# A change to a kernel

A Trainium2 kernel in raw Bass. Each change is traced through the code before it is run; then its result is given, and at the end why.

## The inputs

From the reference program:

~~~python
D_MODEL = 1024
BATCH = 1
SEQ = 512
DEPTH = 1
EPS = 1e-6
NEG = -1e30
A_HEADS = 8
A_KV_HEADS = 2
A_HEAD_DIM = 64
WINDOW = 128
BLOCK = 128
N_BUCKETS = 32
MAX_DISTANCE = 128
B_HEADS = 8
Q_LORA = 384
KV_LORA = 256
NOPE_DIM = 64
ROPE_DIM = 32
V_DIM = 64
ROPE_THETA = 10000.0
A_WIDTH = A_HEADS * A_HEAD_DIM
B_WIDTH = B_HEADS * V_DIM
MIX_WIDTH = A_WIDTH + B_WIDTH
IN_SPLITS = (A_WIDTH, A_KV_HEADS * A_HEAD_DIM, A_KV_HEADS * A_HEAD_DIM, Q_LORA, KV_LORA, ROPE_DIM)
IN_WIDTH = sum(IN_SPLITS)
N_EXPERTS = 16
EXPERT_FF = 1024
CAPACITY_FACTOR = 2
GRID_W = 64
CTX_LEN = 256
N_MIXERS = 2
A_HEADS_2 = 4
A_DK = 128
A_DV = 256
N_DIR = 2
CHUNK = 64
D_FF = 2816
A_PROJ = 2 * A_HEADS_2 * A_DK + A_HEADS_2 * A_DV + D_MODEL + 2 * N_DIR * A_HEADS_2
N_A = sum(1 for i in range(DEPTH) if i % N_MIXERS == 0)
N_B = DEPTH - N_A
_drawn_inputs = setup_inputs
def setup_inputs(seed=0):
    out = dict(first_inputs(seed))
    for name, value in second_inputs(seed + 1).items():
        if name != "x":
            out[name + "_2"] = value
    return out
def setup_inputs(seed=0):
    import zlib
    import numpy as np
    out = dict(_drawn_inputs(seed))
    spreads = {}
    factors = {'a_sink': 8.0,
     'b_mod_2': 3.183,
     'g_mix_2': 3.853,
     'g_ffn_2': 5.35,
     'a_head_gain_2': 8.0,
     'f_b_conv_2': 8.0}
    for name, (base, spread) in spreads.items():
        noise = np.random.default_rng([zlib.crc32(name.encode()), seed]).standard_normal(out[name].shape)
        drawn = base * np.exp(spread * noise) if base else spread * noise
        out[name] = __import__('jax').numpy.asarray(drawn.astype(out[name].dtype))
    for name, factor in factors.items():
        out[name] = (out[name] * factor).astype(out[name].dtype)
    return out
~~~

## The kernel

This version passes the check below. Parts that the changes do not touch are left out, as marked.

~~~python
from contextlib import ExitStack
import math
import numpy as np
import concourse.bass as bass
from concourse import mybir
F32 = mybir.dt.float32
F32R = mybir.dt.float32r
ALU = mybir.AluOpType
ACT = mybir.ActivationFunctionType
AX = mybir.AxisListType
P = 128
S = 512
D = 1024
NT = S // P
KD = D // P
HALF = 512
AH, AKV, AD = 8, 2, 64
CQ, CKV, ROPE, NOPE, VD = 384, 256, 32, 64, 64
BH, BW = 8, 96
# ... lines 20 to 22 left out
NEXP, CAP, PAIRS = 16, 64, 8
# ... lines 24 to 27 left out
CTXN = 256
NCT = CTXN // P
# ... lines 30 to 33 left out
SLOT = 2048
RINGN = 14
NCHUNK = 24 * PAIRS
RING = 0
# ... lines 38 to 40 left out
T16 = 33280
Z = 37376
QKV = 43136
SPARE = 51328
WORDS = 53190
SHARED = {
    "pe_front": "pe_ln1 pe_vec pe_bvec pe_vec2 pe_xT pe_z pe_T",
# ... lines 48 to 54 stand in the diff
    "pe_mlstm": "pe_cb pe_Ms pe_Mt pe_Mo pe_yT pe_w2",
    "pe_ffn": "pe_hF pe_up pe_dn",
    "act_stats": "ssq1 rs1s sqBq sqBk st2s sqA sqG rO2 ssq2 rs2s ssq3 rs3s rsAs rsMs ssq4 rs4s ssq5 rs5s",
# ... lines 58 to 60 left out
    "act_router": "h2T_a h2hi lge affT",
# ... lines 62 to 68 left out
    "dve_window": "As negA esA0 Aden Arec Ap ptA_d sumA",
    "dve_latent": "qb_d kv_d kr0 krr_t krr qkn qrr_t qk mc gcols sumG gate_row ql_b kl_b negB Brec Bp",
# ... lines 71 to 78 stand in the diff
SEM_OF = {step: name for name, steps in SHARED.items() for step in steps.split()}
class Marks:
# ... lines 81 to 88 left out
    def inc(self, name, key=0, by=1):
        shared = SEM_OF.get(name, name)
        self.count[shared] = self.count.get(shared, 0) + by
        self.here[name, key] = self.count[shared]
        return self.sem(name), by
    def at(self, name, key=0):
        return self.sem(name), self.value(name, key)
# ... lines 96 to 100 left out
def constants():
    ident = np.eye(P, dtype=np.float32)
# ... lines 103 to 117 left out
    return np.ascontiguousarray(np.concatenate([ident, slot, slotc, *rot], axis=1)), \
        np.ascontiguousarray(np.concatenate([hot, outside], axis=1))
C_LN1, C_CQ, C_CKV, C_OA, C_OB, C_GMIX, C_GFFN, C_BMOD, C_C, C_CC = 0, 8, 11, 13, 17, 21, 29, 37, 85, 93
# ... lines 121 to 126 stand in the diff
        M = Marks(nc, ctx, known)
        inc, at = M.inc, M.at
        base = -(-nc.sbuf_base // 32) * 32
        SB = ctx.enter_context(nc.sbuf_tensor("sb", [P, WORDS], F32))
        def place(name, off, n, dtype):
            return nc.alloc_sbuf_tensor_at(name, [P, n], dtype, offset=base + 4 * off)
        R_LOW = place("r_low", 0, 12288, F32R)
        R_MID = place("r_mid", 12288, 12288, F32R)
# ... lines 135 to 139 left out
        PS = ctx.enter_context(nc.psum_tensor("ps", [P, 8 * HALF], F32))
        def sb(off, *shape):
            n = int(np.prod(shape))
            v = SB[:, off:off + n]
            if len(shape) == 2:
                return v.rearrange("p (a b) -> p a b", a=shape[0])
            if len(shape) == 3:
                return v.rearrange("p (a b c) -> p a b c", a=shape[0], b=shape[1])
            return v
        def view(v, *shape):
            return v.rearrange("p (a b) -> p a b", a=shape[0])
        def bank(b, n=HALF):
            return PS[:, b * HALF:b * HALF + n]
# ... lines 153 to 157 left out
        ident, slot_row, slot_col, cosT, sinT = small(P), small(CAP), small(1), small(4, 16), small(4, 16)
# ... lines 159 to 168 left out
        ssq, rs = small(16), small(16)
# ... lines 170 to 173 left out
        mc = small(2, 48)
        gs1, gs2, gsc = small(8), small(8), small(8)
# ... lines 176 to 179 left out
        wg = view(place("gate_weights", where[0], KD * 16, F32)[:, :], KD)
        where[0] += KD * 16
        sm4 = small(8)
        aff = small(NT, 16)
# ... lines 184 to 209 left out
        bias = sb(QKV + 4096, AH, 384)
# ... lines 211 to 233 left out
        SLOT_AT = [RING + SLOT * n for n in range(12)] + [T16, T16 + SLOT]
# ... lines 235 to 242 left out
        yehi = place("r_yehi", YEHI, D, F32R)
        yelo = place("r_yelo", YE, D, F32R)
# ... lines 245 to 247 left out
        GT = place("r_gt", SPARE, S, F32R)
        sil = sb(SPARE + 512, S)
        onehot = view(place("r_onehot", SPARE + 1024, NT * P, F32R)[:, :], NT)
# ... lines 251 to 257 stand in the diff
        cn_hi = place("r_cnh", QKV + 6912, ALLN, F32R)[0:36, :]
        cn_lo = place("r_cnl", QKV + 6144, ALLN, F32R)[0:36, :]
        ident_r = place("r_id", QKV + 7680, 40, F32R)[0:36, :]
        gates = sb(Z, 5, ALLN)
        osig = sb(Z, NT, D)
        xs = sb(T16, NT, D)
        ym = sb(T16, NT, D)
# ... lines 265 to 280 left out
        PROJ = [("k", 0), ("k", 1), ("q", 0), ("q", 1)] + [("v", j) for j in range(4)] + [("o", j) for j in range(4)]
# ... lines 282 to 287 left out
        def proj_end(n):
            kind, j = PROJ[n]
            return {"k": ("pe_kc", 2 * j + 1), "q": ("pe_ql", 2 * j + 1), "v": ("pe_v", (j, 5)), "o": ("pe_o", (j, 3))}[kind]
# ... lines 291 to 298 stand in the diff
        wo2_raw = [RAW[:, i * 4096:(i + 1) * 4096] for i in range(2)]
# ... lines 300 to 302 left out
        PIECES = [("up", j) for j in range(6)] + [("down", j) for j in range(3)] \
# ... lines 304 to 311 left out
        def piece_end(q):
            kind, j = PIECES[q]
# ... lines 314 to 325 left out
        bank_of = {}
        EXPERT_ORDER = [("g", 0), ("u", 0), ("g", 1), ("u", 1), ("y", 0), ("y", 1)]
        @block.tensor
        def _(pe):
# ... lines 330 to 336 left out
            def nb(key, *freed_by, banks=8):
                b = turn[0] % banks
                turn[0] += 1
                bank_of[key] = claim(b, *freed_by)
                return b
# ... lines 342 to 349 left out
            for t in range(NT):
                pe.wait_ge(*at(f"x_in{t}"))
                half, odd = divmod(t, 2)
                for k in range(KD):
# ... lines 354 to 356 left out
                    tr = pe.transpose(bank(b)[:, (k % 2) * 256 + odd * P:(k % 2) * 256 + (odd + 1) * P],
# ... lines 358 to 387 left out
            for j in range(10):
                freed = ("qT_" + "da"[j % 2], j) if j < 4 else ("kz", 3) if j == 4 else ("cT", j - 5)
                b = nb(("T", j), freed)
                for t in range(NT):
# ... lines 392 to 396 left out
                    tr = pe.transpose(bank(b)[:, t * P:(t + 1) * P], src, ident)
# ... lines 398 to 428 left out
            for b in range(8):
# ... lines 430 to 436 left out
                for i in range(4):
                    x = nb(("At", b, i), ("ptA_" + "da"[i % 2], (b, i)), banks=5)
                    pe.wait_ge(*at("Ap", (b, i)))
                    for kk in range(nk):
                        tr = pe.transpose(bank(x)[:, kk * P:(kk + 1) * P], pA[:, 4 * (b % 2) + i, kk * P:(kk + 1) * P], ident)
# ... lines 442 to 471 left out
            def turn_mod():
                for r in range(3):
                    x = nb(("mc", r), ("mc", r))
                    pe.wait_ge(*at("modrow", r))
                    for q in range(4):
                        tr = pe.transpose(bank(x)[:, q * P:(q + 1) * P], modrow[:, r, q * P:(q + 1) * P], ident)
                    tr.then_inc(*inc("pe_mc", r))
            def b_heads(h, banks=8):
                for j, src in enumerate((qb, kb)):
                    x = nb(("bT", h, j), (("ql_b", "kl_b")[j], h), banks=banks)
                    for t in range(NT):
                        tr = pe.transpose(PS[0:BW, x * HALF + t * P:x * HALF + (t + 1) * P], src[:, t, h * BW:(h + 1) * BW], ident)
# ... lines 484 to 516 left out
            for u in range(32):
# ... lines 518 to 521 left out
                for kk in range(NT):
                    tr = pe.transpose(bank(x)[:, kk * P:(kk + 1) * P], pB[u % 4][:, kk * P:(kk + 1) * P], ident)
# ... lines 524 to 533 left out
            def out_product(t, part):
                for hf in range(2):
                    x = nb(("wo", t, part, hf), ("x1", (t, part, hf)), banks=7)
                    for k in range(4 * part, 4 * part + 4):
# ... lines 538 to 543 stand in the diff
                    pe.wait_ge(*at("h2", (t, kh)))
                    for k in range(4):
                        tr = pe.transpose(bank(x)[:, k * P:(k + 1) * P], h2[:, t, (4 * kh + k) * P:(4 * kh + k + 1) * P], ident)
                    tr.then_inc(*inc("pe_h2T", (t, kh)))
            def logits(t):
                pe.wait_ge(*at("h2T_d", t))
                pe.wait_ge(*at("h2T_a", t))
                for k in range(KD):
                    mm = pe.matmul(PS[:, 7 * HALF + 16 * t:7 * HALF + 16 * (t + 1)], h2T[:, t % 2, k, :], wr[:, k, :],
                                   start=(k == 0), stop=(k == KD - 1))
                mm.then_inc(*inc("pe_lg", t))
# ... lines 555 to 560 stand in the diff
                    pe.wait_ge(*at("oTb", 7))
# ... lines 562 to 565 left out
                out_product(t, 1)
                if t:
# ... lines 568 to 578 stand in the diff
                tr = pe.transpose(bank(x)[:, t * 16:(t + 1) * 16], posr.bitcast(F32)[:, t * P:(t + 1) * P], ident[0:16, 0:16])
            tr.then_inc(*inc("pe_posT"))
# ... lines 581 to 596 left out
            def turn_xe(i):
                pe.wait_ge(*at("x_xe_d", i))
                pe.wait_ge(*at("x_xe_a", i))
                for j in range(2):
                    claim(6 + j, ("x_xT_" + "da"[j], i))
                    for q in range(4):
                        c, odd = divmod(4 * j + q, 2)
                        tr = pe.transpose(bank(6 + j)[:, q * P:(q + 1) * P], xe[:, 256 * c + odd:256 * (c + 1):2], ident)
                    tr.then_inc(*inc("x_pe_xT", (i, j)))
            def turn_act(i, e):
                claim(3, ("x_aT", (i, e)))
                pe.wait_ge(*at("x_act", (i, e)))
                for fb in range(4):
                    c, odd = divmod(fb, 2)
                    tr = pe.transpose(bank(3)[:, fb * P:(fb + 1) * P], act[:, 256 * c + odd:256 * (c + 1):2], ident)
# ... lines 612 to 676 left out
            for t in range(NT):
                pe.wait_ge(*at("xs", t))
                if t == NT - 1:
                    pe.wait_ge(*at("xn_a"))
                for k in range(KD):
                    x = nb(("hT", k), ("hT", k)) if t == 0 else bank_of["hT", k]
                    tr = pe.transpose(bank(x)[:, t * P:(t + 1) * P], xn[:, t, k * P:(k + 1) * P], ident)
                    if t == NT - 1:
# ... lines 685 to 696 stand in the diff
                row = ident_r[:, 32 * d + h:32 * d + h + 1].broadcast_to([36, P])
                for part in (cn_hi, cn_lo):
                    pe.matmul(PS[:, 6 * HALF + 256:7 * HALF], row, part[:, 0:CTXN], start=(part is cn_hi), stop=(part is cn_lo))
                for part in (cn_hi, cn_lo):
                    mm = pe.matmul(bank(7), row, part[:, CTXN:ALLN], start=(part is cn_hi), stop=(part is cn_lo))
                mm.then_inc(*inc("pe_cb", (h, d)))
            for m_, (kind, j) in enumerate(PROJ):
                pe.wait_ge(*at("plo", m_))
                w_h, w_l = view(p_hi(m_), KD), view(p_lo(m_), KD)
                if kind in "kq":
                    for (hi, lo, n), name in ((lat, kind + "l"), (con, "kc"))[0:2 if kind == "k" else 1]:
                        if m_ == 0 and name == "kc":
                            gate_rows(*con, "gc", "hcT_h", ("hcT_l", "hcT_l"))
                        for h in (2 * j, 2 * j + 1):
                            c = slice(h % 2 * P, (h % 2 + 1) * P)
                            x = nb((name, h), (name, h))
                            for k in range(KD):
# ... lines 714 to 720 stand in the diff
                        c = slice(t * P, (t + 1) * P)
                        mm = split_product(bank(x, 256), hi[k][:, c], lo[k][:, c], w_h[:, k, :], w_l[:, k, :], k == 0, k == KD - 1)
                    mm.then_inc(*inc("pe_" + kind, (j, tt)))
                if (kind, j) == ("o", 2):
# ... lines 725 to 727 left out
                if (kind, j) == ("v", 3):
                    x = nb("mcol", ("mcol", 0), ("floor", 0))
                    pe.wait_ge(*at("Mn", "last"))
                    for n in range(NT):
                        for i in range(2):
                            tr = pe.transpose(bank(x)[:, (2 * n + i) * 36:(2 * n + i + 1) * 36], Mn[0:36, i, n * P:(n + 1) * P],
                                              ident[0:36, 0:36])
                    tr.then_inc(*inc("pe_mcol"))
            def m_scores(u):
# ... lines 737 to 741 left out
                pe.matmul(bank(b + 1), qTm[:, h, n * P:(n + 1) * P], kTm[:, h, CTXN:ALLN], start=True, stop=True).then_inc(*inc("pe_Ms", u))
            def m_values(u):
# ... lines 744 to 748 left out
                for j in range(6):
                    mm = pe.matmul(bank(x, MDV), ptM[:, u % 2, j * P:(j + 1) * P], vm[:, j, h * MDV:(h + 1) * MDV],
                                   start=(j == 0), stop=(j == 5))
                mm.then_inc(*inc("pe_Mo", u))
# ... lines 753 to 758 stand in the diff
            m_scores(1)
            for u in range(16):
# ... lines 761 to 769 left out
                for j in range(6):
                    tr = pe.transpose(bank(4 + j // 3)[:, (j % 3) * P:(j % 3 + 1) * P], dw[u % 3][:, 0, j * P:(j + 1) * P], ident)
# ... lines 772 to 778 left out
            for k in range(KD):
                pe.wait_ge(*at("yn", int(k >= 6)))
                x = nb(("yT", k), ("yT_l", k))
                for t in range(NT):
                    tr = pe.transpose(bank(x)[:, t * P:(t + 1) * P], ym[:, t, k * P:(k + 1) * P], ident)
# ... lines 784 to 812 left out
            for t in range(NT):
                pe.wait_ge(*at("xf", t))
                for k in range(KD):
                    x = nb(("hF", k), ("hF_d", k)) if t == 0 else bank_of["hF", k]
                    tr = pe.transpose(bank(x)[:, t * P:(t + 1) * P], xs[:, t, k * P:(k + 1) * P], ident)
# ... lines 818 to 872 left out
        def _(eng):
            act_ = nc.scalar.activation
            def copy(o, i_, scale=1.0, bias=0.0):
                return act_(o, i_, ACT.Identity, bias=bias, scale=scale)
# ... lines 877 to 953 left out
            for n in range(4):
                g, e = divmod(n, 2)
                copy(kz[64 * e:64 * e + 64, g, :], bank(bank_of["T", 4])[64 * g:64 * g + 64, :],
                     scale=col2[64 * g:64 * g + 64, C_AK:C_AK + 1]).then_inc(*inc("kz", n))
# ... lines 958 to 966 left out
            for b in range(8):
# ... lines 968 to 981 left out
                for e in range(2):
                    a = copy(oT[:, 2 * g + e, n * P:(n + 1) * P], bank(bank_of["Ao", b])[:, e * P:(e + 1) * P],
                             scale=col1[:, C_OA + 2 * g + e:C_OA + 2 * g + e + 1])
# ... lines 985 to 1015 left out
            def b_exp(u):
# ... lines 1017 to 1019 left out
                act_(pB[u % 4], bank(bank_of["Bs", u]), ACT.Exp, bias=negB[:, u:u + 1],
                     accum_out=sumB[:, u:u + 1]).then_inc(*inc("Be", u))
            def b_out(g):
# ... lines 1023 to 1027 left out
                copy(oT[:, 4 + g // 2, g % 2 * 256:(g % 2 + 1) * 256], bank(bank_of["Bo", g], 256),
                     scale=col1[:, C_OB + g // 2:C_OB + g // 2 + 1]).then_inc(*inc("oTb", g))
# ... lines 1030 to 1051 left out
            act_(rO, rO, ACT.Sqrt).then_inc(*inc("rO2"))
            def h2_evac(t):
                eng.wait_ge(*at("pe_h2T", (t, 1)))
                if t >= 2:
                    eng.wait_ge(*at("pe_lg", t - 2))
# ... lines 1057 to 1075 stand in the diff
            def x_cols(i):
                eng.wait_ge(*at("x_pe_xT", (i, 1)))
                copy(xeT[:, 4:8, :], bank(7).rearrange("p (k q) -> p k q", k=4)).then_inc(*inc("x_xT_a", i))
            def y_rows(i, e):
                eng.wait_ge(*at("x_used", 24 * i + 16 + 4 * e + 3))
                b = 1 + e
                copy(ye[64 * e:64 * e + 64, 0:HALF], PS[0:64, b * HALF:(b + 1) * HALF]).then_inc(*inc("x_ye_a", (i, e)))
            x_rows(0)
            x_cols(0)
            for i in range(PAIRS):
# ... lines 1086 to 1103 left out
                copy(yehi[:, :], ye, scale=gcol[:, i % 2:i % 2 + 1]).then_inc(*inc("x_yhi", i))
# ... lines 1105 to 1108 left out
                copy(p_hi(n), p_raw(n)).then_inc(*inc("phi", n))
            round_proj(0)
# ... lines 1111 to 1141 stand in the diff
                    eng.wait_ge(*at("pe_cb", (h, d)))
                    copy(cb[h % 2][:, d, :], PS[:, 6 * HALF + 256:8 * HALF]).then_inc(*inc("cb", (h, d)))
# ... lines 1144 to 1160 left out
            for n, (kind, j) in enumerate(PROJ):
                if n + 2 < len(PROJ):
                    round_proj(n + 2)
                if kind == "k":
                    for h in (2 * j, 2 * j + 1):
                        eng.wait_ge(*at("pe_kl", h))
                        copy(kTm[:, h, CTXN:ALLN], bank(bank_of["kl", h]), scale=MDK ** -0.5).then_inc(*inc("kl", h))
                    for h in (2 * j, 2 * j + 1):
                        eng.wait_ge(*at("pe_kc", h))
                        copy(kTm[:, h, 0:CTXN], bank(bank_of["kc", h], CTXN), scale=MDK ** -0.5).then_inc(*inc("kc", h))
                if n == 0:
                    eng.wait_ge(*at("gabs"))
                    act_(gates[0:36, 2, :], gates[0:36, 2, :], ACT.Exp, scale=-1.0).then_inc(*inc("gexp"))
# ... lines 1174 to 1180 stand in the diff
                    eng.wait_ge(*at("pe_mcol"))
                    cols = bank(bank_of["mcol"], 288).rearrange("p (n j r) -> p n j r", j=2, r=36)
                    for d in range(2):
                        a = act_(floor[:, :, d, :], cols[:, :, 1, 32 * d:32 * d + 4], ACT.Exp, scale=-1.0)
                    a.then_inc(*inc("floor"))
                    eng.wait_ge(*at("cn", "last"))
                    copy(ident_r[:, 0:36], ident[0:36, 0:36])
                    copy(cn_hi, cn[0:36, :]).then_inc(*inc("cnh"))
                if kind == "o":
                    for t in range(NT):
                        eng.wait_ge(*at("pe_o", (j, t)))
# ... lines 1192 to 1261 left out
            for q, (kind, j) in enumerate(PIECES):
# ... lines 1263 to 1266 left out
                for f in (2 * j, 2 * j + 1) if kind == "up" else ():
# ... lines 1268 to 1272 left out
                    copy(conv[:, f % 3, :], bank(bank_of["gate", f]), scale=col2[:, C_CONV + NF + f:C_CONV + NF + f + 1],
                         bias=col2[:, C_BCONV + f:C_BCONV + f + 1]).then_inc(*inc("cv1", f))
# ... lines 1275 to 1285 left out
        def _(eng):
            ve = nc.vector
            def mean_eps(o, i_, n):
                return ve.tensor_scalar(o, i_, 1.0 / n, EPS, ALU.mult, ALU.add)
# ... lines 1290 to 1498 left out
            for t in range(NT):
                c = slice(4 + t, 5 + t)
                for part in range(2):
                    for hf in range(2):
                        o = x_res[:, t, hf * HALF:(hf + 1) * HALF]
                        if part:
                            eng.wait_ge(*at("x1", (t, 0, hf)))
                        eng.wait_ge(*at("pe_wo", (t, part, hf)))
                        ve.scalar_tensor_tensor(o, bank(bank_of["wo", t, part, hf]), rO[:, 4 * part + t:4 * part + t + 1], o,
                                                ALU.mult, ALU.add).then_inc(*inc("x1", (t, part, hf)))
                        if part and hf == 0:
                            eng.wait_ge(*at("ssq2", (t, 0)))
                            mean_eps(rs[:, c], ssq[:, 4 + 2 * t:5 + 2 * t], D).then_inc(*inc("rs2h", t))
# ... lines 1512 to 1517 stand in the diff
                eng.wait_ge(*at("rs2s", t))
                ve.reciprocal(rs[:, c], rs[:, c]).then_inc(*inc("rs2", t))
                eng.wait_ge(*at("rs2", t))
                for hf in range(2):
                    s_ = slice(hf * HALF, (hf + 1) * HALF)
                    ve.scalar_tensor_tensor(h2[:, t, s_], x_res[:, t, s_], rs[:, c], g2row[:, s_], ALU.mult, ALU.mult).then_inc(*inc("h2", (t, hf)))
# ... lines 1524 to 1534 left out
            ve.tensor_tensor(aff, tmp64, sm4[:, 4:8].unsqueeze(2).broadcast_to([P, NT, 16]), ALU.mult).then_inc(*inc("aff"))
# ... lines 1536 to 1621 left out
            def xn_rows(t):
                eng.wait_ge(*at("rs3s", t))
                ve.reciprocal(rs[:, 8 + t:9 + t], rs[:, 8 + t:9 + t]).then_inc(*inc("rs3", t))
                eng.wait_ge(*at("rs3", t))
                n = HALF if t == NT - 1 else D
                ve.tensor_scalar(xn[:, t, 0:n], x_res[:, t, 0:n], rs[:, 8 + t:9 + t], None, ALU.mult).then_inc(*inc("xs", t))
            def rest_of_proj(n):
                eng.wait_ge(*at("phi", n))
                ve.tensor_tensor(p_lo(n), p_raw(n), p_hi(n).bitcast(F32), ALU.subtract).then_inc(*inc("plo", n))
            rest_of_proj(0)
            rest_of_wg()
            for n in range(8):
# ... lines 1634 to 1641 stand in the diff
                    rs3_mean(n // 2 - 1)
            xn_rows(2)
            rs3_mean(3)
            xn_rows(3)
            for k in range(KD):
                eng.wait_ge(*at("pe_hT", k))
                ve.tensor_scalar(hT_x[k], bank(bank_of["hT", k]), gs1[:, k:k + 1], mc[:, 0, k:k + 1], ALU.mult, ALU.add).then_inc(*inc("hT", k))
                if k >= 2 and k % 2 == 0:
                    eng.wait_ge(*at("hT_h", k - 1))
# ... lines 1651 to 1658 stand in the diff
                x = bank_of[name] * HALF
                for q in range(4):
                    d = q % 2
                    src = PS[32 * q:32 * q + 4, x:x + n]
                    dst = gates[32 * d:32 * d + 4, q // 2, lo:lo + n]
                    a = ve.tensor_scalar(dst, src[:, ::-1] if d else src, col2[32 * q:32 * q + 4, C_BG:C_BG + 1], None, ALU.add)
# ... lines 1665 to 1673 stand in the diff
            eng.wait_ge(*at("gl"))
            ve.scalar_tensor_tensor(TM, LF, -1.0, LF, ALU.mult, ALU.max).then_inc(*inc("gabs"))
            eng.wait_ge(*at("gln"))
            ve.scalar_tensor_tensor(LF, LF, 0.0, TM, ALU.min, ALU.subtract).then_inc(*inc("lf"))
            eng.wait_ge(*at("lf"))
            one_row = ones[0:36, 0:1].broadcast_to([36, ALLN])
            ve.tensor_tensor_scan(BC, one_row, LF, 0.0, ALU.mult, ALU.add).then_inc(*inc("bc"))
            eng.wait_ge(*at("bc"))
            ve.tensor_tensor(CC, IT, BC, ALU.subtract).then_inc(*inc("cc"))
            eng.wait_ge(*at("cc"))
            ve.tensor_tensor_scan(TM, CC, CC, 0.0, ALU.max, ALU.max).then_inc(*inc("mm"))
            ve.tensor_copy(cn[0:36, :], CC)
            eng.wait_ge(*at("mm"))
            ve.tensor_tensor(BC, BC, TM, ALU.add).then_inc(*inc("bm"))
# ... lines 1688 to 1691 left out
            ve.tensor_copy(Mn[32:36, 1, :], gates[32:36, 3, CTXN:ALLN][:, ::-1]).then_inc(*inc("Mn", "last"))
            ve.tensor_copy(cn[32:36, 0:CTXN], gates[32:36, 4, 0:CTXN][:, ::-1])
            ve.tensor_copy(cn[32:36, CTXN:ALLN], gates[32:36, 4, CTXN:ALLN][:, ::-1]).then_inc(*inc("cn", "last"))
            for n, (kind, j) in enumerate(PROJ):
                if n + 2 < len(PROJ):
                    rest_of_proj(n + 2)
                if kind == "q":
                    for h in (2 * j, 2 * j + 1):
# ... lines 1700 to 1706 stand in the diff
                    eng.wait_ge(*at("bmod_in"))
                    for r, j4, i in GATE_AT:
                        row = modrow[32 * j4:32 * j4 + 1, r, :]
                        a = ve.tensor_tensor(row, row, bmrow[32 * j4:32 * j4 + 1, r - 1, :], ALU.add)
                    a.then_inc(*inc("gate_row"))
                if (kind, j) == ("v", 3):
                    eng.wait_ge(*at("floor"))
                    cols = bank(bank_of["mcol"], 288).rearrange("p (n j r) -> p n j r", j=2, r=36)
                    for d in range(2):
                        a = ve.tensor_scalar(negM[:, :, d, :], cols[:, :, 0, 32 * d:32 * d + 4], -1.0, None, ALU.mult)
                    a.then_inc(*inc("mcol"))
# ... lines 1718 to 1859 left out
        def _(eng):
# ... lines 1861 to 1863 left out
            def rows(dst, r, name, n):
                eng.dma_start(dst[r:r + n, :], I[name].rearrange("a (r c) -> (a r) c", c=P)).then_inc(*inc("vec_in", "last", 16))
            eng.dma_start(v2[C_CONV:C_CONV + 66, :], I["f_w_conv_2"].rearrange("a k (r c) -> (a k r) c", c=P)).then_inc(*inc("vec_in", "last", 16))
            rows(v2, C_BCONV, "f_b_conv_2", NF)
            rows(v2, C_HG, "a_head_gain_2", 8)
            for r, name in ((C_AQ, "a_q_norm_g"), (C_AK, "a_k_norm_g")):
                for e in range(2):
                    eng.dma_start(v2[r:r + 1, 64 * e:64 * e + 64], I[name]).then_inc(*inc("vec_in", "last", 16))
            eng.dma_start(v2[C_BQN:C_BQN + 1, 0:64], I["b_qn_g"]).then_inc(*inc("vec_in", "last", 16))
            eng.dma_start(v2[C_BKN:C_BKN + 1, 0:64], I["b_kn_g"]).then_inc(*inc("vec_in", "last", 16))
            for q in range(4):
                eng.dma_start(v2[C_BG:C_BG + 1, 32 * q:32 * q + 4], I["a_b_gate_2"][:, 4 * q:4 * q + 4]).then_inc(*inc("vec_in", "last", 16))
# ... lines 1876 to 1881 stand in the diff
            eng.memset(Mn[0:36, :, :], 0.0).then_inc(*inc("g0"))
# ... lines 1883 to 1885 left out
            for k in range(KD):
                eng.wait_ge(*at("hcT_h", k))
                eng.tensor_tensor(hcT_lo[k], hcT_x[k], hcT_hi[k].bitcast(F32), ALU.subtract).then_inc(*inc("hcT_l", k))
# ... lines 1889 to 1908 left out
        def _(sp):
# ... lines 1910 to 1934 left out
            def expert_load(c):
                kind, e = EXPERT_ORDER[c % 24 // 4]
                s = c % RINGN
                if c >= RINGN:
                    sp.wait_ge(*at("x_used", c - RINGN))
                sp.dma_start(ring[s].rearrange("p j f -> p (j f)"), experts["guy".index(kind)][c // 24 * 2 + e, c % 4]).then_inc(*inc(f"w_slot{s}", c, 16))
            sp.wait_ge(*at("pe_mod", 15))
            for c in range(4):
                expert_load(c)
            sp.wait_ge(*at("pe_Bo", 7))
# ... lines 1945 to 1960 stand in the diff
            for q in range(3, len(PIECES)):
# ... lines 1962 to 1973 left out
                    sp.dma_start(view(w_raw(n - 8), 4)[:, 0:nf, :], dwn[:, f0:f0 + nf, :]).then_inc(*inc(f"big{n % 3}", n, 16))
# ... lines 1975 to 1980 stand in the diff
                    for r, j4, i in GATE_AT:
                        sp.dma_start(bmrow[32 * j4:32 * j4 + 1, r - 1, :], I["b_mod_2"][:, (4 * r + j4) * HALF:(4 * r + j4 + 1) * HALF]).then_inc(*inc("bmod_in", 0, 16))
# ... lines 1983 to 2023 left out
~~~

## The check

Each version is built for the chip and then run in the instruction-level simulator with its race detector on. The run must end, and the outputs must be finite and agree with the reference within bounds. A version can fail by a data race, a semaphore race, a deadlock, NaN or inf, wrong values, a read of memory that it has not written, or a refusal by the build. The simulator fills memory that was never written with NaN and refuses most reads of bytes that still belong to an earlier tile. The race detector takes semaphore waits and drains, with what follows from them, as order. Queue order serves between TensorE's matmuls and transposes, except in the row-tile case below; on another engine it does not order a compute instruction's write after an earlier compute instruction's read, whatever the distance. It also counts as data races, when nothing orders them, two engines on one PSUM bank and 32-partition quadrant, reads included; two matmuls from different row tiles of one tiling mode into one bank and quadrant; and two Pool instructions in which different Q7 cores both read or both write the same 16 partitions, the cores being counted from each operand's start partition. A wait on an engine's compute instruction covers its earlier compute instructions. Most reads of SBUF or PSUM bytes last written under another tensor's name are refused, padding included.

## Change 1, to the kernel above

~~~diff
--- before.py
+++ after.py
@@ -48,7 +48,7 @@
     "pe_window": "pe_As pe_At pe_Ao pe_mod",
     "pe_latent": "pe_qb pe_kv pe_mc pe_bT pe_Bs pe_Bt pe_Bo pe_on",
     "pe_route": "pe_wo pe_h2T pe_lg pe_affT pe_posT",
-    "pe_proj": "pe_hT pe_hcT pe_gl pe_gc pe_kl pe_kc pe_ql pe_v pe_mcol pe_o",
+    "pe_proj": "pe_hT pe_gl pe_gc pe_kl pe_kc pe_ql pe_v pe_mcol pe_o",
     "pe_moe": "x_pe_posb x_pe_g x_pe_xe x_pe_xT x_pe_aT x_pe_sc x_used",
     "act_moe": "x_sil x_aT x_xe_a x_xT_a x_ye_a x_yhi",
     "dve_moe": "x_selcur x_onehot x_GT x_xe_d x_xT_d x_gcol x_act x_ye_d x_ylo x_add",
@@ -71,8 +71,9 @@
     "dve_router": "x1 rs2h h2 h2T_d h2lo lgx lgm lgs lgr aff topk sel slots pos posT",
     "pool_proj": "wg0 g0 hT_l hcT_l",
     "dve_ctx": "rsce rsc",
-    "act_ctx": "ssqc rscs xc",
-    "dve_proj": "xs hT hT_m hcT plo wg_lo gl gc gabs lf bc cc mm bm Mn cn ql v_d mcol",
+    "act_ctx": "ssqc rscs xc hcT vc",
+    "pe_ctx": "pe_hcT pe_vc",
+    "dve_proj": "xs hT hT_m plo wg_lo gl gc gabs lf bc cc mm bm Mn cn ql v_d mcol",
     "dve_mlstm": "cnl Mw Mw1 Mw3 Mw2 Mr Mp_d ptM_d yn yT_l w2lo x2m x2",
     "dve_ffn": "xf hF_d hm cv0 cv gm x3m x3 fin wlo",
 }
@@ -121,6 +122,8 @@
 C_CONV, C_BCONV, C_HG, C_AQ, C_AK, C_BQN, C_BKN, C_BG = 0, 66, 88, 96, 97, 98, 99, 100
 def program(nc, I, out, known):
     gate_dram = nc.dram_tensor("gate_rows_dram", (2, D), F32, kind="Internal").ap()
+    hc_dram = nc.dram_tensor("ctx_cols_dram", (P, KD * CTXN), F32, kind="Internal").ap()
+    vc_dram = nc.dram_tensor("ctx_values_dram", (P, NCT * HALF), F32, kind="Internal").ap()
     bvec_dram = nc.dram_tensor("bias_rows_dram", (AH, P, S), F32, kind="Internal").ap()
     ctx = ExitStack()
     with ctx:
@@ -251,7 +254,10 @@
         vm = sb(12288, 6, D)
         kTm = sb(18432, MH, ALLN)
         qTm = sb(21504, MH, S)
-        xc = [sb(SLOT_AT[10], D), sb(SLOT_AT[10] + D, D)]
+        xc = [sb(SLOT_AT[6], D), sb(SLOT_AT[6] + D, D)]
+        hcT = sb(SLOT_AT[7], KD, CTXN)
+        vc = sb(SLOT_AT[6], NCT, HALF)
+        w_vc = sb(SLOT_AT[10], KD, HALF)
         xn = sb(12288, NT, D)
         cn = sb(QKV + 6144, ALLN)
         Mn = sb(QKV + 6912, 2, S)
@@ -291,8 +297,10 @@
         hT_hi = [R_H[:, k * S:(k + 1) * S] for k in range(KD)]
         hT_lo, hT_x = ([place(f"r_h{n}{k}", T16 + k * S, S, dt)[:, :] for k in range(KD)] for n, dt in (("l", F32R), ("x", F32)))
         hcT_hi = [R_H[:, 4096 + k * CTXN:4096 + (k + 1) * CTXN] for k in range(KD)]
-        hcT_lo, hcT_x = ([place(f"r_c{n}{k}", (12288 + 11264, T16 + 7936)[k // 4] + k % 4 * CTXN, CTXN, dt)[:, :] for k in range(KD)]
-                         for n, dt in (("l", F32R), ("x", F32)))
+        CTX_AT = 12288 + 11264, T16 + 7936
+        hcT_lo = [place(f"r_cl{k}", CTX_AT[k // 4] + k % 4 * CTXN, CTXN, F32R)[:, :] for k in range(KD)]
+        hc_half = [place(f"r_cx{i}", CTX_AT[i], 4 * CTXN, F32) for i in range(2)]
+        hcT_x = [hc_half[k // 4][:, k % 4 * CTXN:(k % 4 + 1) * CTXN] for k in range(KD)]
         wg_hi, wg_lo = (view(R_MID[:, 4096 + i * D:4096 + (i + 1) * D], KD) for i in range(2))
         yT_hi = [R_MID[:, k * S:(k + 1) * S] for k in range(KD)]
         yT_lo = [R_MID[:, 4096 + k * S:4096 + (k + 1) * S] for k in range(KD)]
@@ -538,6 +546,36 @@
                         mm = pe.matmul(bank(x), oT[:, k, t * P:(t + 1) * P], w_o[:, k, hf * HALF:(hf + 1) * HALF],
                                        start=(k == 4 * part), stop=(k == 4 * part + 3))
                     mm.then_inc(*inc("pe_wo", (t, part, hf)))
+            def turn_context():
+                for tt in range(NCT):
+                    pe.wait_ge(*at("xc", tt))
+                for k in range(KD):
+                    if k % 2 == 0:
+                        x = nb(("hcT", k // 2), ("hcT", k + 1), banks=7)
+                    for tt in range(NCT):
+                        o = k % 2 * CTXN + tt * P
+                        tr = pe.transpose(bank(x)[:, o:o + P], xc[tt][:, k * P:(k + 1) * P], ident)
+                    if k % 2:
+                        tr.then_inc(*inc("pe_hcT", k // 2))
+            def turn_affinities():
+                x2 = nb("affT", ("affT", 0), banks=7)
+                pe.wait_ge(*at("aff"))
+                for t in range(NT):
+                    tr = pe.transpose(PS[0:16, x2 * HALF + t * P:x2 * HALF + (t + 1) * P], aff[:, t, :], ident)
+                tr.then_inc(*inc("pe_affT"))
+            def context_values():
+                pe.wait_ge(*at("w_vc"))
+                pe.wait_ge(*at("hcT", KD - 1))
+                for k in range(KD):
+                    for tt in range(NCT):
+                        if k == 0:
+                            nb(("vc", tt), ("vc", tt), banks=7)
+                        mm = pe.matmul(bank(bank_of["vc", tt]), hcT[:, k, tt * P:(tt + 1) * P], w_vc[:, k, :],
+                                       start=(k == 0), stop=(k == KD - 1))
+                        if k == KD - 1:
+                            mm.then_inc(*inc("pe_vc", tt))
+                    if k == 0:
+                        turn_affinities()
             def turn_h2(t):
                 for kh in range(2):
                     x = nb(("h2T", t, kh), ("h2T_" + "da"[kh], t), banks=7)
@@ -555,6 +593,8 @@
             pe.wait_ge(*at("wr_in"))
             pe.wait_ge(*at("w_o"))
             for t in range(NT):
+                if t == NT - 1:
+                    turn_context()
                 out_product(t, 0)
                 if t == 0:
                     out_squares(1)
@@ -568,11 +608,7 @@
                     logits(t - 1)
             turn_h2(3)
             logits(3)
-            x2 = nb("affT", ("affT", 0), banks=7)
-            pe.wait_ge(*at("aff"))
-            for t in range(NT):
-                tr = pe.transpose(PS[0:16, x2 * HALF + t * P:x2 * HALF + (t + 1) * P], aff[:, t, :], ident)
-            tr.then_inc(*inc("pe_affT"))
+            context_values()
             x = nb("posT", ("posT", 0), banks=7)
             pe.wait_ge(*at("pos"))
             for t in range(NT):
@@ -685,12 +721,6 @@
                         tr.then_inc(*inc("pe_hT", k))
             pe.wait_ge(*at("wg_lo"))
             gate_rows(*lat, "gl", "hT_h", ("hT_l", "hT_m"))
-            for k in range(KD):
-                x = nb(("hcT", k), ("hcT", k))
-                for t in range(NCT):
-                    pe.wait_ge(*at("xc", t))
-                    tr = pe.transpose(bank(x)[:, t * P:(t + 1) * P], xc[t][:, k * P:(k + 1) * P], ident)
-                tr.then_inc(*inc("pe_hcT", k))
             def m_bcast(h, d):
                 claim(6, ("cb", (h, d)))
                 claim(7, ("cb", (h, d)))
@@ -714,7 +744,7 @@
                                 mm = split_product(bank(x, n), w_h[:, k, c], w_l[:, k, c], hi[k], lo[k], k == 0, k == KD - 1)
                             mm.then_inc(*inc("pe_" + name, h))
                     continue
-                for tt in range(6 if kind == "v" else NT):
+                for tt in range(NCT if (kind, j) in (("v", 0), ("v", 1)) else 0, 6 if kind == "v" else NT):
                     x = nb((kind, j, tt), ("v_" + "da"[tt % 2], (j, tt)) if kind == "v" else ("osig", (j, tt)))
                     (hi, lo, n), t = (lat, tt) if kind == "o" else (con, tt) if tt < 2 else (lat, tt - 2)
                     for k in range(KD):
@@ -753,6 +783,7 @@
             pe.wait_ge(*at("ql", 3))
             pe.wait_ge(*at("kl", 3))
             pe.wait_ge(*at("kc", 3))
+            pe.wait_ge(*at("vc_in"))
             pe.wait_ge(*at("v_d", (3, 4)))
             pe.wait_ge(*at("v_a", (3, 5)))
             m_scores(0)
@@ -1057,19 +1088,41 @@
                 copy(h2T[:, t % 2, 4:8, :], bank(bank_of["h2T", t, 1]).rearrange("p (k q) -> p k q", k=4)).then_inc(*inc("h2T_a", t))
                 copy(h2hi[t][:, :], h2[:, t, :]).then_inc(*inc("h2hi", t))
             for t in range(NT):
+                if t == NT - 1:
+                    for k in range(KD):
+                        eng.wait_ge(*at("pe_hcT", k // 2))
+                        o = k % 2 * CTXN
+                        act_(hcT[:, k, :], bank(bank_of["hcT", k // 2])[:, o:o + CTXN], ACT.Identity, scale=gsc[:, k:k + 1],
+                             bias=mc[:, 1, k:k + 1]).then_inc(*inc("hcT", k))
                 if t:
                     h2_evac(t - 1)
+                if t == 1:
+                    eng.wait_ge(*at("rsce"))
+                    act_(rs[:, 12:14], rs[:, 12:14], ACT.Sqrt).then_inc(*inc("rscs"))
                 for hf in range(2):
                     eng.wait_ge(*at("x1", (t, 1, hf)))
                     act_(junk2[:, hf * HALF:(hf + 1) * HALF], x_res[:, t, hf * HALF:(hf + 1) * HALF], ACT.Square,
                          accum_out=ssq[:, 4 + 2 * t + hf:5 + 2 * t + hf]).then_inc(*inc("ssq2", (t, hf)))
                 eng.wait_ge(*at("rs2e", t))
                 act_(rs[:, 4 + t:5 + t], rs[:, 4 + t:5 + t], ACT.Sqrt).then_inc(*inc("rs2s", t))
+                if t == 0:
+                    eng.wait_ge(*at("xc_in"))
+                    for tt in range(NCT):
+                        if tt:
+                            eng.wait_ge(*at("ssqc", tt - 1))
+                        act_(sb(SLOT_AT[7], D), xc[tt], ACT.Square, accum_out=ssq[:, 12 + tt:13 + tt]).then_inc(*inc("ssqc", tt))
+                if t == 1:
+                    eng.wait_ge(*at("rsc"))
+                    for tt in range(NCT):
+                        copy(xc[tt], xc[tt], scale=rs[:, 12 + tt:13 + tt]).then_inc(*inc("xc", tt))
             h2_evac(3)
             eng.wait_ge(*at("lgm"))
             act_(tmp64, tmp64, ACT.Exp).then_inc(*inc("lge"))
             eng.wait_ge(*at("pe_affT"))
             copy(work, PS[0:16, bank_of["affT"] * HALF:(bank_of["affT"] + 1) * HALF]).then_inc(*inc("affT"))
+            for tt in range(NCT):
+                eng.wait_ge(*at("pe_vc", tt))
+                copy(vc[:, tt, :], bank(bank_of["vc", tt])).then_inc(*inc("vc", tt))
             def x_rows(i):
                 eng.wait_ge(*at("x_pe_xe", (i, 1)))
                 copy(xe[:, HALF:D], bank(7)).then_inc(*inc("x_xe_a", i))
@@ -1111,31 +1164,21 @@
             eng.wait_ge(*at("wg_in"))
             eng.wait_ge(*at("wg0"))
             copy(wg_hi.rearrange("p k (q c) -> p k q c", c=32)[:, :, :, 0:4], wg.rearrange("p k (q c) -> p k q c", c=4)).then_inc(*inc("wg_hi"))
-            eng.wait_ge(*at("xc_in"))
-            for t in range(NCT):
-                if t:
-                    eng.wait_ge(*at("ssqc", t - 1))
-                act_(sb(T16, D), xc[t], ACT.Square, accum_out=ssq[:, 12 + t:13 + t]).then_inc(*inc("ssqc", t))
             for t in range(NT):
                 eng.wait_ge(*at("x_add", (PAIRS - 1, 2 * t + 1)))
-                eng.wait_ge(*(at("ssq3", t - 1) if t else at("ssqc", NCT - 1)))
+                if t:
+                    eng.wait_ge(*at("ssq3", t - 1))
                 act_(sb(T16, D), x_res[:, t, :], ACT.Square, accum_out=ssq[:, 8 + t:9 + t]).then_inc(*inc("ssq3", t))
                 eng.wait_ge(*at("rs3e", t))
                 act_(rs[:, 8 + t:9 + t], rs[:, 8 + t:9 + t], ACT.Sqrt).then_inc(*inc("rs3s", t))
-                if t == 0:
-                    eng.wait_ge(*at("rsce"))
-                    act_(rs[:, 12:14], rs[:, 12:14], ACT.Sqrt).then_inc(*inc("rscs"))
             eng.wait_ge(*at("rs3", NT - 1))
             copy(xn[:, NT - 1, HALF:D], x_res[:, NT - 1, HALF:D], scale=rs[:, 11:12]).then_inc(*inc("xn_a"))
             for k in range(KD):
                 eng.wait_ge(*at("hT", k))
                 copy(hT_hi[k], hT_x[k]).then_inc(*inc("hT_h", k))
-            eng.wait_ge(*at("rsc"))
-            for t in range(NCT):
-                copy(xc[t], xc[t], scale=rs[:, 12 + t:13 + t]).then_inc(*inc("xc", t))
             round_proj(1)
+            eng.wait_ge(*at("hc_in"))
             for k in range(KD):
-                eng.wait_ge(*at("hcT", k))
                 copy(hcT_hi[k], hcT_x[k]).then_inc(*inc("hcT_h", k))
             def m_cb(h):
                 for d in range(2):
@@ -1174,7 +1217,7 @@
                     eng.wait_ge(*at("gexp"))
                     act_(gates[0:36, 2, :], gates[0:36, 2, :], ACT.Ln, bias=1.0).then_inc(*inc("gln"))
                 if kind == "v":
-                    for tt in (1, 3, 5):
+                    for tt in (1, 3, 5)[j < 2:]:
                         eng.wait_ge(*at("pe_v", (j, tt)))
                         copy(vm[:, tt, j * 256:(j + 1) * 256], bank(bank_of["v", j, tt], 256)).then_inc(*inc("v_a", (j, tt)))
                 if (kind, j) == ("v", 3):
@@ -1512,6 +1555,12 @@
                     if t and not part:
                         h2_evac(t - 1)
                         h2_rest(t - 1)
+                    if t == 1 and not part:
+                        eng.wait_ge(*at("ssqc", NCT - 1))
+                        mean_eps(rs[:, 12:14], ssq[:, 12:14], D).then_inc(*inc("rsce"))
+                    if t == 1 and part:
+                        eng.wait_ge(*at("rscs"))
+                        ve.reciprocal(rs[:, 12:14], rs[:, 12:14]).then_inc(*inc("rsc"))
                 eng.wait_ge(*at("rs2h", t))
                 eng.wait_ge(*at("ssq2", (t, 1)))
                 ve.scalar_tensor_tensor(rs[:, c], ssq[:, 5 + 2 * t:6 + 2 * t], 1.0 / D, rs[:, c], ALU.mult, ALU.add).then_inc(*inc("rs2e", t))
@@ -1634,8 +1683,6 @@
                 add_rows(PAIRS - 1, n)
                 if n == 3:
                     rs3_mean(0)
-                    eng.wait_ge(*at("ssqc", NCT - 1))
-                    mean_eps(rs[:, 12:14], ssq[:, 12:14], D).then_inc(*inc("rsce"))
                 if n in (4, 6):
                     xn_rows(n // 2 - 2)
                 if n in (5, 7):
@@ -1651,8 +1698,6 @@
                     ve.tensor_tensor(hT_lo[k - 1], hT_x[k - 1], hT_hi[k - 1].bitcast(F32), ALU.subtract).then_inc(*inc("hT_m", k - 1))
             eng.wait_ge(*at("hT_h", KD - 1))
             ve.tensor_tensor(hT_lo[KD - 1], hT_x[KD - 1], hT_hi[KD - 1].bitcast(F32), ALU.subtract).then_inc(*inc("hT_m", KD - 1))
-            eng.wait_ge(*at("rscs"))
-            ve.reciprocal(rs[:, 12:14], rs[:, 12:14]).then_inc(*inc("rsc"))
             IT, LF, TM, BC, CC = (gates[0:36, j, :] for j in range(5))
             def add_gate_bias(name, lo, n):
                 eng.wait_ge(*at("pe_" + name))
@@ -1665,9 +1710,6 @@
                 a.then_inc(*inc(name))
             eng.wait_ge(*at("g0"))
             add_gate_bias("gl", CTXN, S)
-            for k in range(KD):
-                eng.wait_ge(*at("pe_hcT", k))
-                ve.tensor_scalar(hcT_x[k], bank(bank_of["hcT", k], CTXN), gsc[:, k:k + 1], mc[:, 1, k:k + 1], ALU.mult, ALU.add).then_inc(*inc("hcT", k))
             rest_of_proj(1)
             add_gate_bias("gc", 0, CTXN)
             eng.wait_ge(*at("gc"))
@@ -1700,7 +1742,7 @@
                         eng.wait_ge(*at("pe_ql", h))
                         ve.tensor_copy(qTm[:, h, :], bank(bank_of["ql", h])).then_inc(*inc("ql", h))
                 if kind == "v":
-                    for tt in (0, 2, 4):
+                    for tt in (0, 2, 4)[j < 2:]:
                         eng.wait_ge(*at("pe_v", (j, tt)))
                         ve.tensor_copy(vm[:, tt, j * 256:(j + 1) * 256], bank(bank_of["v", j, tt], 256)).then_inc(*inc("v_d", (j, tt)))
                 if (kind, j) == ("v", 0):
@@ -1876,6 +1918,10 @@
             eng.dma_start(gq.rearrange("p a b -> p (a b)"), I["b_qr_g"].broadcast_to([P, ROPE])).then_inc(*inc("rope_in", 0, 16))
             eng.dma_start(gk.rearrange("p a b -> p (a b)"), I["b_kr_g"].broadcast_to([P, ROPE])).then_inc(*inc("rope_in", 0, 16))
             eng.dma_start(sink, I["a_sink"].broadcast_to([P, AH])).then_inc(*inc("rope_in", 0, 16))
+            eng.wait_ge(*at("hcT", KD - 1))
+            eng.dma_start(hc_dram, hcT.rearrange("p k q -> p (k q)")).then_inc(*inc("hc_out", 0, 16))
+            eng.wait_ge(*at("vc", NCT - 1))
+            eng.dma_start(vc_dram, vc.rearrange("p t f -> p (t f)")).then_inc(*inc("vc_out", 0, 16))
             eng.wait_ge(*at("x_used", NCHUNK - 1))
             eng.memset(R_MID[:, 4096:4096 + 2 * D].bitcast(F32), 0.0).then_inc(*inc("wg0"))
             eng.memset(gates[0:36, 0:2, :], 0.0)
@@ -1945,16 +1991,28 @@
             sp.dma_start(x_res, xv).then_inc(*inc("x_again", 0, 16))
             sp.dma_start(g2row, I["ln2_g"].broadcast_to([P, D])).then_inc(*inc("g2_in", 0, 16))
             sp.wait_ge(*at("pe_on", 1))
-            for c in range(4, 8):
-                expert_load(c)
-            sp.wait_ge(*at("pe_wo", (3, 1, 1)))
-            sp.dma_start(wg, I["a_w_in_2"].rearrange("a (k p) n -> p (a k) n", p=P)[:, :, 3072:3088]).then_inc(*inc("wg_in", 0, 16))
-            for c in range(8, NCHUNK):
-                expert_load(c)
-            sp.wait_ge(*at("x_used", NCHUNK - RINGN))
             for t in range(NCT):
                 sp.dma_start(xc[t], I["ctx_2"][0, t * P:(t + 1) * P, :]).then_inc(*inc("xc_in", 0, 16))
+            for c in range(4, 6):
+                expert_load(c)
             aw = I["a_w_in_2"].rearrange("a (k p) n -> p (a k) n", p=P)
+            sp.wait_ge(*at("pe_wo", (3, 1, 1)))
+            sp.dma_start(w_vc, aw[:, :, 1024:1024 + HALF]).then_inc(*inc("w_vc", 0, 16))
+            sp.dma_start(wg, I["a_w_in_2"].rearrange("a (k p) n -> p (a k) n", p=P)[:, :, 3072:3088]).then_inc(*inc("wg_in", 0, 16))
+            for c in (8, 9, 12, 13):
+                expert_load(c)
+            sp.wait_ge(*at("hc_out"))
+            sp.wait_ge(*at("pe_vc", NCT - 1))
+            expert_load(7)
+            expert_load(10)
+            expert_load(11)
+            sp.wait_ge(*at("vc_out"))
+            expert_load(6)
+            for c in range(RINGN, NCHUNK):
+                expert_load(c)
+            sp.wait_ge(*at("x_used", NCHUNK - 8))
+            for i in range(2):
+                sp.dma_start(hc_half[i][:, :], hc_dram[:, 4 * CTXN * i:4 * CTXN * (i + 1)]).then_inc(*inc("hc_in", 0, 16))
             ow = I["a_w_out_2"].rearrange("a (k p) n -> p (a k) n", p=P)
             uw = I["f_w_up_2"].rearrange("a (k p) n -> p (a k) n", p=P)
             freed = {8: proj_end(11), 9: ("pe_w2", (0, 3)), 10: ("pe_w2", (1, 3))}
@@ -1975,6 +2033,9 @@
             dwn = I["f_w_down_2"].rearrange("a (f p) n -> p (a f) n", p=P)
             for n, (kind, j) in enumerate(PROJ):
                 sp.wait_ge(*(at(*proj_end(n - 3)) if n >= 3 else at("x_used", NCHUNK - 10 + n)))
+                if n == 3:
+                    for t in range(NCT):
+                        sp.dma_start(vm[:, t, 0:HALF], vc_dram[:, t * HALF:(t + 1) * HALF]).then_inc(*inc("vc_in", 0, 16))
                 lo = {"k": 512, "q": 0, "v": 1024, "o": 2048}[kind] + 256 * j
                 sp.dma_start(view(p_raw(n), KD), aw[:, :, lo:lo + 256]).then_inc(*inc(f"proj{n % 3}", n, 16))
                 if n == 5:
~~~

### Trace

1. Hunks in diff order.
- Semaphores: `pe_hcT` moves to a new `pe_ctx` with `pe_vc`. `hcT` moves from `dve_proj` to `act_ctx`, joined by `vc`.
- New DRAM scratch: `hc_dram` [128, 2048] and `vc_dram` [128, 1024].
- Placement: `xc` and `vc` at slot 6 (words 12288..14335 and 12288..13311), `hcT` at slot 7 (14336..16383), `w_vc` at slots 10-11 (20480..24575). `hcT_x` becomes views of two tensors `r_cx0`, `r_cx1` at 23552 and 41216.
- PE: `turn_context` before `out_product(3, 0)`; `context_values` with `turn_affinities` inside; the old `hcT` transposes go; v0 and v1 skip tt 0, 1; a wait on `vc_in`.
- ACT: context norm and `hcT` evacuation move into the router loop; `vc` copies; a wait on `hc_in`; v loop `[j < 2:]`.
- DVE: `rsce`, `rsc` move up; the `hcT` evacuation goes; v loop `[j < 2:]`.
- Pool: two stores to DRAM.
- SP: `xc` earlier, `w_vc`, reordered expert loads, `hc_half` and `vm` reloads.

2. Is slot 6/7 free for `xc` and the junk square? The old code loaded chunks 4..7 into those slots after `sp.wait_ge(*at("pe_on", 1))`. The `xc` DMAs now follow that same wait. ACT's write to `sb(SLOT_AT[7], D)` follows `xc_in`, so it too follows `pe_on` 1. Both DMAs use key 0, so `at("xc_in")` is 32, the full count.

3. ACT neighbours in the context norm. The two squares write the same junk, separated by `ssqc` tt-1. `copy(xc[tt], xc[tt])` overwrites what the squares read; the chain `ssqc` 1 → `rsce` → `rscs` → `rsc` precedes it. `hcT` overwrites the junk at t = 3 after `pe_hcT`, which follows `xc`. `ssq` columns 4..11 belong to `ssq2` (5 + 2·3 = 11) and 12..13 to the context; `rs` 4..7 against 12..13. The lines of earlier `ssq`/`rs` uses are left out.

4. Can the router loop deadlock? At t = 0 ACT ends with `ssqc`, needing only `xc_in`. DVE at t = 1 part 0 does `h2_evac(0)`, `h2_rest(0)` (needs ACT `h2hi` 0, issued at the start of ACT t = 1), then `rsce`. ACT waits `rsce` after `h2_evac(0)`, then gives `rscs`. DVE part 1 waits `ssq2 (1,0)`, which ACT issues after `rscs` and `x1 (1,1,0)`, then `rsc`. ACT waits `rsc` after `rs2s` 1. Every wait is met forward. At t = 3 ACT waits `pe_hcT`; PE reaches `turn_context` after `turn_h2(1)` and `logits(1)` at most, needing ACT work of t ≤ 2 only. `h2_evac(2)` follows the `hcT` copies, and `turn_h2(2)` is later on PE. No cycle here.

5. Banks of `turn_context`. Four claims in a 7-bank rotation, each freed by `("hcT", k + 1)`, i.e. 1, 3, 5, 7, the last reader of each bank. Offsets o = 0, 128, 256, 384 fill 512 columns; `pe_hcT` rides the last transpose. `gsc` and `mc` are now read by ACT earlier. `mc` comes from `turn_mod` in the latent phase; the writer of `gsc` is left out, though `gcols` sits in `dve_latent`, which DVE passes before the `x1` marks ACT waits on.

6. Bank order in `context_values`: vc0 = b, vc1 = b+1, affT = b+2, posT = b+3 modulo 7. Transposes into b+2 clear no bits of the open groups in b, b+1; the Trainium skill, PSUM — Partial Sum Buffer, confines that clearing to the output's bank. ACT frees affT first, then vc0, vc1. `pos` depends on `affT` alone, not on `vc`. Bank 7 holding logits is outside the rotation.

7. Is `w_vc` at slots 10-11 safe? It follows `pe_wo (3,1,1)`, the wait that guarded chunks 10 and 11 before. That wait is met without `w_vc`. Chunks 10, 11 load after `pe_vc` 1; chunk 7 after `hc_out` and `pe_vc` 1, covering both readers of `hcT`; chunk 6 after `vc_out`. `vc` overwrites `xc[0]`, read by transposes that `pe_vc` covers. Chunk 14 waits `x_used` 0 after all 0..13 are issued, so the ring does not stall. Operands are `SB` views in fp32 on both sides; each matmul output is 512 columns.

8. Values. `aw[:, :, 1024:1536]` is v columns for j = 0, 1 (lo = 1024 + 256j). `vc[:, tt, :]` maps to `vm[:, t, 0:HALF]`. `(1,3,5)[True:]` = (3,5), `(0,2,4)[True:]` = (2,4), matching PE's range(2, 6). `proj_end` for v is still `(j, 5)`. `hc_dram` half i holds k = 4i..4i+3, matching `hcT_x[k]`. The plain fp32 product replaces the split product with no loss.

9. Is the `vm` reload ordered after `xn`? `vm[:, 0:2, 0:512]` lies in 12288..13823, under `xn`, which the `pe_hT` transposes read. The DMA follows `proj_end(0)` = `pe_kc` 1, later on PE than those transposes, which in turn followed `xs` and `xn_a`. `vc_out` was awaited earlier on SP. PE reads after `vc_in` = 32. This closes.

10. The `hc_half` reload waits `x_used` 184. `r_cx0` covers 23552..24575, the upper half of slot 11 (22528..24575). Chunks in slot 11 are 11 + 14n; the last is 179, as 193 > 191. 184 covers 179. Slots 10 and 11 are idle after chunks 178, 179.

11. Does `r_cx1` at 41216..42239 hold live expert-phase data at `x_used` 184? It lies in the region from Z = 37376 to QKV = 43136. Before, DVE wrote it only after all `add_rows`. Now a DMA lands at chunk 184, the first y chunk of pair 7 (184 − 168 = 16), with the y products, `yehi`/`yelo` and scatter of pair 7 still to run. Slots 12-13 end at 37375, so the ring is clear. The offsets of `xe`, `xeT`, `act`, `ye`, YEHI and YE are left out. `gates` = `sb(Z, 5, 768)` ends at 37376 + 3840 = 41216, so it only abuts. The printed lines show no overlap, and they do not exclude one.

12. Names on the reloaded bytes. The DMA writes `r_cx{i}`; ACT reads the same name after `hc_in` = 32. Pool reads `hcT_x[k]` after `hcT_h` k, which follows `hc_in`, then writes `r_cl{k}` over the same columns; ACT's read of them is covered by `hcT_h` k. Other k use disjoint columns, still last written as `r_cx`.

13. Removed waits. The first `ssq3` square into `sb(T16, D)` lost `ssqc` 1 and `xc_in`, but keeps `x_add (7, 1)`, which follows the y products of pair 7 and so chunk 180 in slot 12. PE lost `xc` waits before the projection; `gate_rows` for the context still names `hcT_h` and `hcT_l`. `proj` loads keep their own `x_used` 182 + n.

14. Pool queue. The stores wait `hcT` 7 and `vc` 1 before `x_used` 191; neither mark depends on later Pool work. Source and destination are fp32, one 128-partition DMA each. The increments of `act_ctx` run `ssqc`, `rscs`, `xc`, `hcT`, `vc` on one engine, those of `pe_ctx` on PE alone.

15. Weighing. No printed line yields a certain fault. The riskiest new access is the `hc_half` DMA: for `r_cx0` it is closed by `sp.wait_ge(*at("x_used", NCHUNK - 8))`, and for `r_cx1` it depends on unprinted offsets. The earlier `gsc` read and the ring name changes are lesser risks. The forecast is a pass, with a data race as the main alternative.

Verdict before the run: it passes the check (chance of passing: 62 in 100).

### Result

The version passed the check.

## Why change 1 passed

A near version read memory that it had not written, or went out of bounds:

~~~text
RuntimeError: Attempt to read data for sbuf tensor r_cx0_131 (id: 89) accessed memory that's potentially conflicting with
  - sb (line 133, 
~~~

From that version to this one:

~~~diff
--- before.py
+++ after.py
@@ -298,6 +298,8 @@
         hT_lo, hT_x = ([place(f"r_h{n}{k}", T16 + k * S, S, dt)[:, :] for k in range(KD)] for n, dt in (("l", F32R), ("x", F32)))
         hcT_hi = [R_H[:, 4096 + k * CTXN:4096 + (k + 1) * CTXN] for k in range(KD)]
-        hcT_lo, hcT_x = ([place(f"r_c{n}{k}", (12288 + 11264, T16 + 7936)[k // 4] + k % 4 * CTXN, CTXN, dt)[:, :] for k in range(KD)]
-                         for n, dt in (("l", F32R), ("x", F32)))
+        CTX_AT = 12288 + 11264, T16 + 7936
+        hcT_lo = [place(f"r_cl{k}", CTX_AT[k // 4] + k % 4 * CTXN, CTXN, F32R)[:, :] for k in range(KD)]
+        hc_half = [place(f"r_cx{i}", CTX_AT[i], 4 * CTXN, F32) for i in range(2)]
+        hcT_x = [hc_half[k // 4][:, k % 4 * CTXN:(k % 4 + 1) * CTXN] for k in range(KD)]
         wg_hi, wg_lo = (view(R_MID[:, 4096 + i * D:4096 + (i + 1) * D], KD) for i in range(2))
         yT_hi = [R_MID[:, k * S:(k + 1) * S] for k in range(KD)]
@@ -2011,5 +2013,5 @@
             sp.wait_ge(*at("x_used", NCHUNK - 8))
             for i in range(2):
-                sp.dma_start(sb((12288 + 11264, T16 + 7936)[i], 4 * CTXN), hc_dram[:, 4 * CTXN * i:4 * CTXN * (i + 1)]).then_inc(*inc("hc_in", 0, 16))
+                sp.dma_start(hc_half[i][:, :], hc_dram[:, 4 * CTXN * i:4 * CTXN * (i + 1)]).then_inc(*inc("hc_in", 0, 16))
             ow = I["a_w_out_2"].rearrange("a (k p) n -> p (a k) n", p=P)
             uw = I["f_w_up_2"].rearrange("a (k p) n -> p (a k) n", p=P)
~~~

The weakest place is the reload of the context columns from `hc_dram` into words 23552..24575 and 41216..42239. The rule comes from the check and the message: most reads of SBUF or PSUM bytes last written under another tensor's name are refused. In the near version the DMA destination was `sb((12288 + 11264, T16 + 7936)[i], 4 * CTXN)`, a view of `sb`, while `hcT_x[k]` were separately placed tensors `r_cx{k}`. The first printed read, ACT's `copy(hcT_hi[k], hcT_x[k])` at k = 0, named `r_cx0` over bytes last written as `sb`, the pair in the message. In the kernel before the change the DVE `tensor_scalar` wrote `hcT_x[k]` under its own name, so the mismatch could not arise.

This version places `hc_half` as two tensors of 1024 words, writes them with `sp.dma_start(hc_half[i][:, :], ...)`, and takes `hcT_x[k]` as slices of them, so writer and readers share a name. Order comes from `sp.wait_ge(*at("x_used", NCHUNK - 8))` before the DMA and `eng.wait_ge(*at("hc_in"))` before the read. The addresses are the same in both versions, so the near fault is one of naming; neither version is shown on a chip (not run).

The trace in hindsight. The forecast was right. Step 12 decided it: the DMA writes `r_cx{i}` and ACT and Pool read that same name after `hc_in`, the point on which the near version failed. One sentence of step 11 is false as written: the printed lines do show an overlap with `r_cx1`, since `osig = sb(Z, NT, D)` covers 37376..41471 and so the first 256 words of 41216..42239. It is not expert-phase data: the `o` projections come last in `PROJ`, after the `k` and `v` products that use the context columns. Step 11's doubt about live expert-phase data under `r_cx1` at `x_used` 184, and step 5's doubt about the writer of `gsc`, are settled for the simulator's check by the pass. Steps 3, 5 and 11 rested on left-out lines; steps 4, 6 and 13 inferred unprinted bodies (`h2_rest`, `pos`, `gate_rows`, `add_rows`) from names.

To carry over. When an engine's write to a placed SBUF tensor is replaced by a DMA reload, check that the DMA destination is the same named tensor the later readers use, not a view of another tensor at the same offset.
